# A change to a kernel

A Trainium2 kernel in Tile. Each change is traced through the code before it is run; then its result is given, and at the end why.

## The inputs

From the reference program:

~~~python
D_MODEL = 1024
BATCH = 1
SEQ = 1024
DEPTH = 1
N_META = 16
ATT_HEAD_DIM = 64
ATT_HEADS = D_MODEL // 128
ATT_WIDTH = ATT_HEADS * ATT_HEAD_DIM
Q_BLOCK = 128
SSM_WIDTH = D_MODEL // 2
SSM_GROUP_CH = 16
SSM_GROUPS = SSM_WIDTH // SSM_GROUP_CH
SSM_STATE = 64
DT_MIN = 0.001
DT_MAX = 0.1
IN_COLS = 3 * ATT_WIDTH + SSM_WIDTH + 2 * D_MODEL
MOE_GROUPS = 4
EXPERTS_PER_GROUP = 8
N_EXPERTS = MOE_GROUPS * EXPERTS_PER_GROUP
INNER_TOP_K = 2
EXPERT_FF = D_MODEL // 2
MOE_BLOCK = 128
RMS_EPS = 1e-6
NEG_BIG = -1e30
kernel_name = "hybrid_stickbreak_s5_hmoe_block"
_drawn_inputs = setup_inputs
def setup_inputs(seed: int = 0) -> dict:
    key = jax.random.key(seed)
    ks = jax.random.split(key, 32)
    nrm = jax.random.normal
    f32 = jnp.float32
    D, G, P, C, S = D_MODEL, SSM_GROUPS, SSM_STATE, SSM_GROUP_CH, SSM_WIDTH
    lam_im0 = math.pi * jnp.arange(P, dtype=f32)
    return {
        "x": nrm(ks[0], (BATCH, SEQ, D), f32),
        "meta_tokens": nrm(ks[1], (N_META, D), f32),
        "norm_mix_g": 1.0 + 0.01 * nrm(ks[2], (DEPTH, D), f32),
        "w_in": nrm(ks[3], (DEPTH, D, IN_COLS), f32) * D ** -0.5,
        "ssm_lambda_re": -0.5 + 0.01 * nrm(ks[4], (DEPTH, G, P), f32),
        "ssm_lambda_im": lam_im0 + 0.01 * nrm(ks[5], (DEPTH, G, P), f32),
        "ssm_log_dt": jax.random.uniform(ks[6], (DEPTH, G), f32, math.log(DT_MIN), math.log(DT_MAX)),
        "ssm_b_re": nrm(ks[7], (DEPTH, G, P, C), f32) * (2 * C) ** -0.5,
        "ssm_b_im": nrm(ks[8], (DEPTH, G, P, C), f32) * (2 * C) ** -0.5,
        "ssm_c_re": nrm(ks[9], (DEPTH, G, C, P), f32) * P ** -0.5,
        "ssm_c_im": nrm(ks[10], (DEPTH, G, C, P), f32) * P ** -0.5,
        "ssm_d": nrm(ks[11], (DEPTH, S), f32),
        "ssm_glu_w": nrm(ks[12], (DEPTH, S, S), f32) * S ** -0.5,
        "ssm_glu_b": 0.01 * nrm(ks[13], (DEPTH, S), f32),
        "w_branch_attn": nrm(ks[14], (DEPTH, ATT_WIDTH, D), f32) * ATT_WIDTH ** -0.5,
        "w_branch_ssm": nrm(ks[15], (DEPTH, S, D), f32) * S ** -0.5,
        "w_out": nrm(ks[16], (DEPTH, D, D), f32) * D ** -0.5,
        "norm_ffn_g": 1.0 + 0.01 * nrm(ks[17], (DEPTH, D), f32),
        "router_group_w": nrm(ks[18], (DEPTH, D, MOE_GROUPS), f32) * D ** -0.5,
        "router_group_b": 0.01 * nrm(ks[19], (DEPTH, MOE_GROUPS), f32),
        "router_expert_w": nrm(ks[20], (DEPTH, D, N_EXPERTS), f32) * D ** -0.5,
        "router_expert_b": 0.01 * nrm(ks[21], (DEPTH, N_EXPERTS), f32),
        "expert_w1": nrm(ks[22], (DEPTH, N_EXPERTS, D, EXPERT_FF), f32) * D ** -0.5,
        "expert_w3": nrm(ks[23], (DEPTH, N_EXPERTS, D, EXPERT_FF), f32) * D ** -0.5,
        "expert_w2": nrm(ks[24], (DEPTH, N_EXPERTS, EXPERT_FF, D), f32) * EXPERT_FF ** -0.5,
        "norm_final_g": 1.0 + 0.01 * nrm(ks[25], (D,), f32),
    }
def setup_inputs(seed=0):
    import zlib
    import numpy as np
    out = dict(_drawn_inputs(seed))
    spreads = {}
    factors = {'meta_tokens': 4.266,
     'norm_mix_g': 3.888,
     'ssm_lambda_re': 8.0,
     'ssm_glu_b': 7.956,
     'norm_ffn_g': 2.861,
     'router_group_b': 3.491,
     'router_expert_b': 4.307,
     'norm_final_g': 5.606}
    for name, (base, spread) in spreads.items():
        noise = np.random.default_rng([zlib.crc32(name.encode()), seed]).standard_normal(out[name].shape)
        drawn = base * np.exp(spread * noise) if base else spread * noise
        out[name] = jnp.asarray(drawn.astype(out[name].dtype))
    for name, factor in factors.items():
        out[name] = (out[name] * factor).astype(out[name].dtype)
    return out
~~~

## The kernel

This version passes the check below. Parts that the changes do not touch are left out, as marked.

~~~python
import math
from contextlib import ExitStack
import numpy as np
import concourse.bass as bass
import concourse.tile as tile
from concourse import mybir
from concourse._compat import with_exitstack
from concourse.masks import make_identity
F32 = mybir.dt.float32
F32R = mybir.dt.float32r
BF = mybir.dt.bfloat16
I32 = mybir.dt.int32
AF = mybir.ActivationFunctionType
OP = mybir.AluOpType
PSUM = bass.MemoryType.PSUM
DRAM = bass.MemoryType.DRAM
D = 1024
S = 1024
NM = 16
L = S + NM
NT = S // 128
KD = D // 128
HD = 64
G = 32
CH = 16
T = 8
NCH = L // T
NE = 32
FF = 512
EPS = 1e-6
BIG = 1.0e30
RN = 12582912.0
OOB = 1 << 24
SSM_STEPS = 26
CH3 = ((0, 352), (352, 696), (696, 1040))
CH2 = ((NM, NM + 512), (NM + 512, L))
def _f(ap):
    return ap.bitcast(F32)
def weave(main, fill, n_main, n_fill):
    done = 0
    for k in range(n_main):
        next(main, None)
        while done * n_main < (k + 1) * n_fill:
            next(fill, None)
            done += 1
def drain(*gens):
    for g in gens:
        for _ in g:
            pass
@with_exitstack
def tile_block(ctx, tc, i, out):
    nc = tc.nc
    V, A, P = nc.vector, nc.scalar, nc.gpsimd
    def pool(c, name, bufs=1, side=None, **kw):
        return c.enter_context(tc.tile_pool(name=name, bufs=bufs, side=side, reuse_waits="tile", **kw))
    def bcast(src, n):
        return bass.AP(tensor=src.tensor, offset=src.offset, ap=[[0, 128], [1, n]])
    con = pool(ctx, "con")
    dr = pool(ctx, "dr", space=DRAM)
    ident = con.tile([128, 128], F32, name="ident")
    make_identity(nc, ident)
    u_d = dr.tile([512, T, NCH], F32, name="u_d")
    y_d = dr.tile([512, T, 128], F32, name="y_d")
    attn_d = dr.tile([512, S], F32, name="attn_d")
    gate_d = dr.tile([2 * D, S], F32, name="gate_d")
    h2_d = dr.tile([S, D], F32, name="h2_d")
    hn_d = dr.tile([S, D], F32, name="hn_d")
    tab_d = dr.tile([1024, NE * 4], I32, name="tab_d")
    ye_d = dr.tile([2 * S, D], F32, name="ye_d")
    def split(h, l, src, heng=None, leng=None):
        (A if heng is None else heng).copy(h, src)
        (V if leng is None else leng).tensor_sub(l, src, _f(h))
    def rstd(p, r, ss, n):
        a = p.tile([128, 1], F32, name="rs_a")
        b = p.tile([128, 1], F32, name="rs_b")
        t = p.tile([128, 1], I32, name="rs_t")
        V.tensor_scalar(a[:n], ss[:n], 1.0 / D, EPS, op0=OP.mult, op1=OP.add)
        V.tensor_scalar(t[:n], a[:n].bitcast(I32), 1, None, op0=OP.logical_shift_right)
        V.tensor_scalar(r[:n].bitcast(I32), t[:n], -1.0, 1597463007.0, op0=OP.mult, op1=OP.add)
        for _ in range(4):
            V.scalar_tensor_tensor(b[:n], r[:n], a[:n], r[:n], op0=OP.mult, op1=OP.mult)
            V.tensor_scalar(b[:n], b[:n], -0.5, 1.5, op0=OP.mult, op1=OP.add)
            V.tensor_mul(r[:n], r[:n], b[:n])
    def norm(p, dst, x, g, n=128):
        ss = p.tile([128, 1], F32, name="ss")
        r = p.tile([128, 1], F32, name="rs_r")
        A.activation(dst[:n], x[:n], AF.Square, accum_out=ss[:n])
        rstd(p, r, ss, n)
        V.scalar_tensor_tensor(dst[:n], x[:n], r[:n], g[:n], op0=OP.mult, op1=OP.mult)
    def mm3(ps, wh, wl, xh, xl, first, last):
        nc.tensor.matmul(ps, lhsT=wh, rhs=xh, start=first, stop=False)
        nc.tensor.matmul(ps, lhsT=wh, rhs=xl, start=False, stop=False)
        nc.tensor.matmul(ps, lhsT=wl, rhs=xh, start=False, stop=last)
    with ExitStack() as ca:
        ps = pool(ca, "ps", space=PSUM)
        cw = ExitStack()
        wp = pool(cw, "wp", side="right")
        def load_w(srcs):
            r = wp.tile([128, 8, 128], F32, name="wr", bufs=3)
            k0 = 0
            for s in srcs:
                n = s.shape[1]
                nc.sync.dma_start(r[:, k0:k0 + n, :], s)
                k0 += n
            h = wp.tile([128, 8, 128], F32R, name="wh", bufs=2)
            l = wp.tile([128, 8, 128], F32R, name="wl", bufs=2)
            split(h[:, :k0], l[:, :k0], r[:, :k0])
            return h, l
        win = i["w_in"].rearrange("(k p) c -> p k c", p=128)
        gb = con.tile([128, 4], F32, name="glb")
        nc.scalar.dma_start(gb, i["glu_b"])
        ei = con.tile([128, 128], I32, name="ei")
# ... lines 113 to 115 left out
        with ExitStack() as cx:
            xp = pool(cx, "xp")
            xh = xp.tile([128, KD, L], F32R, name="xh")
            xl = xp.tile([128, KD, L], F32R, name="xl")
            gp = pool(cx, "gp", bufs=2)
            def proj(col, chunks, evac):
                h, l = load_w([win[:, :, col:col + 128]])
                for n0, n1 in chunks:
                    t = ps.tile([128, 512], F32, name="mm", bufs=3)
                    for k in range(KD):
                        mm3(t[:, :n1 - n0], h[:, k, :], l[:, k, :], xh[:, k, n0:n1], xl[:, k, n0:n1], k == 0, k == KD - 1)
                    evac(t, n0, n1)
                    yield
            def gates(ms):
                for m in ms:
                    gt = gp.tile([128, S], F32, name="gt")
                    def ev_g(t, n0, n1):
                        A.activation(gt[:, n0 - NM:n1 - NM], t[:, :n1 - n0], AF.Sigmoid)
                    yield from proj(2048 + m * 128, CH2, ev_g)
                    nc.sync.dma_start(gate_d[m * 128:m * 128 + 128, :], gt)
            with ExitStack() as c1:
                p = pool(c1, "n1", bufs=2)
                g = p.tile([128, D], F32, name="g", bufs=1)
                nc.scalar.dma_start(g, bcast(i["norm_mix_g"], D))
                def norms():
                    for t in range(NT + 1):
                        n, c0 = (128, NM + (t - 1) * 128) if t else (NM, 0)
                        x = p.tile([128, D], F32, name="x", bufs=3)
                        nc.sync.dma_start(x[:n], i["x"][(t - 1) * 128:t * 128, :] if t else i["meta"])
                        xn = p.tile([128, D], F32, name="xn")
                        norm(p, xn, x, g, n)
                        for hf in range(2):
                            tp = ps.tile([128, 4, 128], F32, name="tr", bufs=2)
                            for q in range(4):
                                k = hf * 4 + q
                                nc.tensor.transpose(tp[:, q, :n], xn[:n, k * 128:k * 128 + 128], ident[:n, :n])
                            ks = slice(hf * 4, hf * 4 + 4)
                            split(xh[:, ks, c0:c0 + n], xl[:, ks, c0:c0 + n], tp[:, :, :n])
                        yield
                def ssm_in():
                    for b in range(4):
                        ut = p.tile([128, T, NCH], F32, name="ut")
                        def ev_u(t, n0, n1):
                            A.copy(ut[:, :, n0 // T:n1 // T], t[:, :n1 - n0].rearrange("p (c t) -> p t c", t=T))
                        yield from proj(1536 + b * 128, CH3, ev_u)
                        nc.sync.dma_start(u_d[b * 128:b * 128 + 128], ut)
                drain(norms())
                drain(ssm_in())
            gen = gates(range(16))
            with ExitStack() as c2:
                weave(ssm(tc, pool(c2, "ssm"), ps, i, ident, u_d, y_d, bcast), gen, SSM_STEPS, 20)
            with ExitStack() as c3:
                ap = pool(c3, "att", bufs=2)
                st = {}
                drain(att_proj(tc, ap, ps, proj, ident, 0, st))
                for hp in range(4):
                    fill = att_proj(tc, ap, ps, proj, ident, hp + 1, st) if hp < 3 else gen
                    weave(att_pair(tc, ap, ps, ident, hp, st, attn_d), fill, 8, 8)
                    if hp < 3:
                        drain(fill)
            drain(gen)
        with ExitStack() as c4:
            mp = pool(c4, "mp")
            mh = mp.tile([128, KD, S], F32R, name="mh")
            ml = mp.tile([128, KD, S], F32R, name="ml")
            with ExitStack() as c5:
                sp = pool(c5, "sp", side="right")
                sh = sp.tile([128, 4, S], F32R, name="sh")
                sl = sp.tile([128, 4, S], F32R, name="sl")
                with ExitStack() as c6:
                    p = pool(c6, "glu", bufs=2)
                    yh = p.tile([128, 4, S], F32R, name="yh", bufs=1)
                    yl = p.tile([128, 4, S], F32R, name="yl", bufs=1)
                    yd = y_d.rearrange("f t c -> f (t c)")
                    for k in range(4):
                        y = p.tile([128, S], F32, name="y", bufs=3)
                        nc.sync.dma_start(y, yd[k * 128:k * 128 + 128, :])
                        split(yh[:, k], yl[:, k], y)
                    wg = i["glu_w"].rearrange("(k p) c -> p k c", p=128)
                    for m in range(4):
                        y = p.tile([128, S], F32, name="y", bufs=3)
                        nc.sync.dma_start(y, yd[m * 128:m * 128 + 128, :])
                        h, l = load_w([wg[:, :, m * 128:m * 128 + 128]])
                        st = p.tile([128, S], F32, name="st", bufs=1)
                        for q in range(2):
                            t = ps.tile([128, 512], F32, name="mm", bufs=3)
                            c = slice(q * 512, q * 512 + 512)
                            for k in range(4):
                                mm3(t, h[:, k, :], l[:, k, :], yh[:, k, c], yl[:, k, c], k == 0, k == 3)
                            sg = p.tile([128, 512], F32, name="sg")
                            A.activation(sg, t, AF.Sigmoid, bias=gb[:, m:m + 1])
                            V.tensor_mul(st.rearrange("p (c t) -> p t c", t=T)[:, q * 4:q * 4 + 4, :],
                                         sg.rearrange("p (t c) -> p t c", t=4),
                                         y[:, c].rearrange("p (t c) -> p t c", t=4))
                        split(sh[:, m], sl[:, m], st)
                p = pool(c5, "br", bufs=2)
                ah = p.tile([128, 4, S], F32R, name="ah", bufs=1)
                al = p.tile([128, 4, S], F32R, name="al", bufs=1)
                for k in range(4):
                    a = p.tile([128, S], F32, name="a", bufs=2)
                    nc.sync.dma_start(a, attn_d[k * 128:k * 128 + 128, :])
                    split(ah[:, k], al[:, k], a)
                wa = i["w_branch_attn"].rearrange("(k p) c -> p k c", p=128)
                wb = i["w_branch_ssm"].rearrange("(k p) c -> p k c", p=128)
                for m in range(KD):
                    h, l = load_w([wa[:, :, m * 128:m * 128 + 128], wb[:, :, m * 128:m * 128 + 128]])
                    ga = p.tile([128, S], F32, name="ga")
                    gb = p.tile([128, S], F32, name="gb")
                    nc.sync.dma_start(ga, gate_d[m * 128:m * 128 + 128, :])
                    nc.sync.dma_start(gb, gate_d[D + m * 128:D + m * 128 + 128, :])
                    for q in range(2):
                        c = slice(q * 512, q * 512 + 512)
                        t = ps.tile([128, 512], F32, name="mm", bufs=3)
                        for k in range(4):
                            mm3(t, h[:, k, :], l[:, k, :], ah[:, k, c], al[:, k, c], k == 0, k == 3)
                        t2 = ps.tile([128, 512], F32, name="qk", bufs=2)
                        for k in range(4):
                            mm3(t2, h[:, 4 + k, :], l[:, 4 + k, :], sh[:, k, c], sl[:, k, c], k == 0, k == 3)
                        V.tensor_mul(ga[:, c], ga[:, c], t)
                        V.tensor_mul(gb[:, c], gb[:, c], t2)
                        P.tensor_add(ga[:, c], ga[:, c], gb[:, c])
                        split(mh[:, m, c], ml[:, m, c], ga[:, c])
            cw.close()
            rp = pool(ctx, "raw", side="right")
            def raw(src, shape):
                r = rp.tile(shape, F32, name="r", bufs=6)
                nc.sync.dma_start(r, src)
                return r
            rt = out_proj(tc, c4, pool, ps, i, ident, mh, ml, h2_d, hn_d, tab_d, norm, split, bcast, con, raw)
    moe(tc, ctx, pool, i, ident, rt, hn_d, ye_d, tab_d, h2_d, norm, split, bcast, con, out, raw)
def ssm(tc, p, ps, i, ident, u_d, y_d, bcast):
    nc = tc.nc
    V, A, P = nc.vector, nc.scalar, nc.gpsimd
    def W(name, shape=(128, G), dt=F32, bufs=1):
        return p.tile(list(shape), dt, name=name, bufs=bufs)
    lr, li, ld = W("lr"), W("li"), W("ld")
    nc.scalar.dma_start(lr, i["lam_re"])
    nc.scalar.dma_start(li, i["lam_im"])
    nc.scalar.dma_start(ld, bcast(i["log_dt"], G))
    sg, nsg = W("sgn", (128, 1)), W("nsgn", (128, 1))
    V.memset(sg[0:64], 1.0)
    V.memset(sg[64:128], -1.0)
    V.tensor_scalar(nsg, sg, -1.0, None, op0=OP.mult)
    def rnd(o, x, scale):
        V.tensor_scalar(o, x, scale, RN, op0=OP.mult, op1=OP.add)
        V.tensor_scalar(o, o, -RN, None, op0=OP.add)
    def exp(o, x):
        k, q, a, c, e = W("ek"), W("eq"), W("ea"), W("ec"), W("ee", dt=I32)
        V.tensor_scalar(c, x, -87.0, 88.0, op0=OP.max, op1=OP.min)
        rnd(k, c, 1.0 / math.log(2))
        V.scalar_tensor_tensor(q, k, -0.693359375, c, op0=OP.mult, op1=OP.add)
        V.scalar_tensor_tensor(q, k, 2.12194440054690583e-4, q, op0=OP.mult, op1=OP.add)
        V.tensor_scalar(a, q, 1 / 5040.0, None, op0=OP.mult)
        for f in (1 / 720.0, 1 / 120.0, 1 / 24.0, 1 / 6.0, 0.5, 1.0):
            V.scalar_tensor_tensor(a, a, f, q, op0=OP.add, op1=OP.mult)
        V.tensor_scalar(a, a, 1.0, None, op0=OP.add)
        V.tensor_scalar(k, k, 127.0, 8388608.0, op0=OP.add, op1=OP.mult)
        V.tensor_copy(e, k)
        V.tensor_mul(o, a, _f(e))
    dt, th, z, mag = W("dt"), W("th"), W("z"), W("mag")
    exp(dt, ld)
    V.tensor_mul(th, li, dt)
    V.tensor_mul(z, lr, dt)
    exp(mag, z)
    k, q, s, c, q2, m = W("k"), W("q"), W("s"), W("c"), W("q2"), W("m_")
# ... lines 281 to 292 left out
    V.scalar_tensor_tensor(s, s, 1.0, q, op0=OP.add, op1=OP.mult)
# ... lines 294 to 296 left out
    V.tensor_scalar(c, c, 1.0, None, op0=OP.add)
# ... lines 298 to 303 left out
    Lr, Li = W("Lr", (128, T + 1, G)), W("Li", (128, T + 1, G))
    V.memset(Lr[:, 0], 1.0)
    V.memset(Li[:, 0], 0.0)
    V.tensor_mul(Lr[:, 1], mag, c)
    V.tensor_mul(Li[:, 1], mag, s)
    t1, t2 = W("t1", (128, 4, G)), W("t2", (128, 4, G))
    n = 1
    while n < T:
        a, b = t1[:, :n], t2[:, :n]
        ar, ai = Lr[:, 1:n + 1], Li[:, 1:n + 1]
        br, bi = (x[:, n:n + 1].to_broadcast([128, n, G]) for x in (Lr, Li))
        V.tensor_mul(a, ai, bi)
        V.tensor_mul(b, ar, br)
# ... lines 317 to 320 left out
        n *= 2
    d8 = W("d8")
    V.tensor_mul(d8, mag, mag)
    V.tensor_mul(d8, d8, d8)
    V.tensor_mul(d8, d8, d8)
    wr, wi, wt = W("wr"), W("wi"), W("wt")
    for _ in range(3):
        V.tensor_mul(wt, s, s)
        V.tensor_mul(wr, c, c)
        V.tensor_mul(wi, c, s)
        V.tensor_sub(c, wr, wt)
        V.tensor_scalar(s, wi, 2.0, None, op0=OP.mult)
    den, nr, fr, fi = W("den"), W("nr"), W("fr"), W("fi")
# ... lines 334 to 336 left out
    V.tensor_add(den, den, nr)
    V.tensor_scalar(nr, Lr[:, 1], -1.0, None, op0=OP.add)
    V.tensor_mul(fr, nr, lr)
    V.tensor_mul(a, Li[:, 1], li)
    V.tensor_add(fr, fr, a)
    V.tensor_mul(fi, Li[:, 1], lr)
    V.tensor_mul(a, nr, li)
    V.tensor_sub(fi, fi, a)
# ... lines 345 to 351 left out
    X, X2, C1, C2, BA, BB, u1 = (W(n, (128, G, CH)) for n in ("X", "X2", "C1", "C2", "BA", "BB", "u1"))
    for x, x2, src in ((X, X2, i["b"]), (C1, C2, i["c"])):
        nc.scalar.dma_start(x, src)
        nc.scalar.dma_start(x2[0:64], src[64:128])
        nc.scalar.dma_start(x2[64:128], src[0:64])
    dd = W("dd", (CH, G))
    nc.scalar.dma_start(dd, i["d_skip"])
    def b16(t):
        return t[:, :, None].to_broadcast([128, G, CH])
    V.tensor_scalar(X2, X2, nsg, None, op0=OP.mult)
    V.tensor_mul(BA, X, b16(fr))
    P.tensor_mul(u1, X2, b16(fi))
    V.tensor_add(BA, BA, u1)
    V.tensor_mul(BB, X2, b16(fr))
    P.tensor_mul(u1, X, b16(fi))
    V.tensor_sub(BB, BB, u1)
    V.tensor_scalar(C1, C1, sg, None, op0=OP.mult)
    V.tensor_scalar(C2, C2, -1.0, None, op0=OP.mult)
    N = NCH - 1
    for blk in range(4):
        gs = slice(8 * blk, 8 * blk + 8)
        def bj(t, n):
            return t[:, gs, None, :].to_broadcast([128, 8, n, CH])
        def lj(t, n, rev=False):
            v = t[:, 0:n, gs]
            if rev:
                v = v[:, ::-1, :]
            return v.rearrange("p j g -> p g j")[:, :, :, None].to_broadcast([128, 8, n, CH])
        yield
        RC, RS = W("RC", (128, 8, N)), W("RS", (128, 8, N))
        V.memset(RC[:, :, 0:1], 1.0)
# ... lines 383 to 407 left out
        E = W("E", (128, 8, 128))
        for g0 in (0, 4):
            tp = ps.tile([128, 4, 128], F32, name="tr", bufs=2)
# ... lines 411 to 413 left out
        KP = W("KP", (CH, 8, 2, 128))
        P.memset(KP[:, :, 0], 0.0)
        for g0 in (0, 4):
            tp = ps.tile([128, 4, 128], F32, name="tr", bufs=2)
# ... lines 418 to 424 left out
        M = W("M", (128, 8, 128))
# ... lines 426 to 429 left out
        U = W("U", (128, 8, NCH), bufs=2)
# ... lines 431 to 435 left out
        for g0, g1 in ((0, 3), (3, 6), (6, 8)):
            bp = ps.tile([128, 3, N], F32, name="qk", bufs=2)
# ... lines 438 to 443 left out
        V.scalar_tensor_tensor(R, m, sg, R, op0=OP.mult, op1=OP.add)
# ... lines 445 to 451 left out
        V.scalar_tensor_tensor(R, m, nsg, R, op0=OP.mult, op1=OP.add)
        yield
        Y = W("Y", (128, 8, 128), bufs=1)
        for h in range(2):
            yp = ps.tile([128, 4, 128], F32, name="mm", bufs=3)
# ... lines 457 to 464 left out
            V.tensor_mul(qq, qq, yp)
            A.activation(qq, qq, AF.Sigmoid, scale=2 * math.sqrt(2 / math.pi))
            V.tensor_mul(Y[:, h * 4:h * 4 + 4], qq, yp)
        for ti in range(T):
            nc.sync.dma_start(bass.AP(tensor=y_d.tensor, offset=y_d.offset + blk * 128 * S + ti * 128,
                                        ap=[[S, CH], [CH * S, 8], [1, 128]]), Y[ti * CH:ti * CH + CH])
def att_proj(tc, p, ps, proj, ident, hp, st):
    nc = tc.nc
    V, A, P = nc.vector, nc.scalar, nc.gpsimd
    if True:
        qs = [p.tile([128, S], F32R, name="qs", bufs=3) for _ in range(2)]
        k1 = [p.tile([128, L], F32R, name="kh", bufs=3) for _ in range(2)]
        k2 = [p.tile([128, L], F32R, name="kl", bufs=3) for _ in range(2)]
        vf = p.tile([128, L], F32, name="vf", bufs=1)
        def ev_q(t, n0, n1):
            n, m = n1 - n0, n0 - NM
            for e in range(2):
                a, b = slice(64 * e, 64 * e + 64), slice(64 - 64 * e, 128 - 64 * e)
                A.copy(qs[e][a, m:m + n], t[a, :n])
                V.tensor_sub(qs[e][b, m:m + n], t[a, :n], _f(qs[e][a, m:m + n]))
        def ev_k(t, n0, n1):
            n = n1 - n0
            for e in range(2):
                a, b = slice(64 * e, 64 * e + 64), slice(64 - 64 * e, 128 - 64 * e)
                A.copy(k1[e][a, n0:n1], t[a, :n])
                A.copy(k1[e][b, n0:n1], t[a, :n])
                V.tensor_sub(k2[e][a, n0:n1], t[a, :n], _f(k1[e][a, n0:n1]))
                V.tensor_sub(k2[e][b, n0:n1], t[a, :n], _f(k1[e][a, n0:n1]))
        def ev_v(t, n0, n1):
            A.copy(vf[:, n0:n1], t[:, :n1 - n0])
        yield from proj(hp * 128, CH2, ev_q)
        yield from proj(512 + hp * 128, CH3, ev_k)
        yield from proj(1024 + hp * 128, CH3, ev_v)
        Vt = p.tile([128, 9, 2, 2, HD], F32R, name="V", bufs=2)
        for t0 in (0, 4, 8):
            ts = range(t0, min(9, t0 + 4))
            tp = ps.tile([128, 4, 2, HD], F32, name="tr", bufs=2)
            n = 128 if t0 < 8 else NM
            for kt in ts:
                c0 = NM + kt * 128 if kt < 8 else 0
                nc.tensor.transpose(tp[:n, kt - t0].rearrange("p a b -> p (a b)"), vf[:, c0:c0 + n], ident)
            m = len(ts)
            A.copy(Vt[:n, t0:t0 + m, :, 0, :], tp[:n, :m])
            V.tensor_sub(Vt[:n, t0:t0 + m, :, 1, :], tp[:n, :m], _f(Vt[:n, t0:t0 + m, :, 0, :]))
        st[hp] = qs, k1, k2, Vt
def att_pair(tc, p, ps, ident, hp, st, attn_d):
    nc = tc.nc
    V, A, P = nc.vector, nc.scalar, nc.gpsimd
    qs, k1, k2, Vt = st[hp]
    if True:
        for e in range(2):
            ao = p.tile([64, S], F32, name="ao", bufs=1)
            for j in range(4):
                wts = []
                for qi in (2 * j, 2 * j + 1):
                    W = NM + 128 * (qi + 1)
                    be = p.tile([128, L], F32, name="be", bufs=3)
                    pr = p.tile([128, L], F32, name="pr", bufs=2)
                    nch = (W + 511) // 512
                    step = -(-W // nch // 8) * 8
                    for c0 in range(0, W, step):
                        c1 = min(W, c0 + step)
                        z = ps.tile([128, 512], F32, name="qk", bufs=2)
                        q = qs[e][:, qi * 128:qi * 128 + 128]
# ... lines 529 to 538 left out
                po = ps.tile([128, 256], F32, name="pv", bufs=1)
                q1 = 2 * j + 1
                items = [(8, 2)] + [(kt, 2) for kt in range(q1)] + [(q1, 1)]
                for b0 in range(0, len(items), 2):
                    blk = items[b0:b0 + 2]
                    tp = ps.tile([128, 2, 2, 128], F32, name="tr", bufs=2)
                    wh = p.tile([128, 2, 2, 128], F32R, name="wth", bufs=3)
                    wl = p.tile([128, 2, 2, 128], F32R, name="wtl", bufs=3)
# ... lines 547 to 556 left out
                    for n, s, q in reg:
                        A.copy(wh[:n, s, q], tp[:n, s, q])
                        V.tensor_sub(wl[:n, s, q], tp[:n, s, q], _f(wh[:n, s, q]))
                    for s, (kt, nq) in enumerate(blk):
                        n = 128 if kt < 8 else NM
                        for r, t in enumerate((wh, wl)):
                            nc.tensor.matmul(po[:, (2 - nq) * 128:256], lhsT=Vt[:n, kt, e].rearrange("p a b -> p (a b)"),
                                             rhs=t[:n, s, 2 - nq:2].rearrange("p a b -> p (a b)"),
                                             start=(b0 + s == 0 and r == 0), stop=(b0 + s == len(items) - 1 and r == 1),
                                             skip_group_check=True)
                A.copy(ao[:, j * 256:j * 256 + 256], po[64:128, :])
                V.tensor_add(ao[:, j * 256:j * 256 + 256], po[0:64, :], ao[:, j * 256:j * 256 + 256])
                if j == 3:
                    nc.sync.dma_start(attn_d[(2 * hp + e) * 64:(2 * hp + e) * 64 + 64, :], ao)
                yield
def out_proj(tc, c4, pool, ps, i, ident, mh, ml, h2_d, hn_d, tab_d, norm, split, bcast, con, raw):
    nc = tc.nc
    V, A, P = nc.vector, nc.scalar, nc.gpsimd
    p = pool(c4, "op", bufs=2)
    wo = i["w_out"].rearrange("(k p) c -> p k c", p=128)
    W = []
    for ku in range(4):
        r = raw(wo[:, ku * 2:ku * 2 + 2, :], [128, 2, D])
        h = p.tile([128, 2, D], F32R, name="woh", bufs=4)
        l = p.tile([128, 2, D], F32R, name="wol", bufs=4)
        split(h, l, r)
        W.append((h, l))
    tri = con.tile([128, 128], BF, name="tri")
    ones = con.tile([128, 128], BF, name="ones")
    V.memset(ones, 1.0)
    P.affine_select(out=tri, in_=ones, pattern=[[1, 128]], base=0, channel_multiplier=-1, compare_op=OP.is_gt, fill=0.0)
    ie = con.tile([128, NE], F32, name="ie")
    P.iota(ie, pattern=[[1, NE]], base=-64, channel_multiplier=0, allow_small_or_imprecise_dtypes=True)
    eg = con.tile([128, 4, 8], F32, name="eg")
    P.iota(eg, pattern=[[1, 4], [0, 8]], base=-64, channel_multiplier=0, allow_small_or_imprecise_dtypes=True)
    rb = con.tile([128, 36], F32, name="rb")
    nc.scalar.dma_start(rb, bcast(i["router_b"], 36))
    rw = con.tile([128, KD, 36], F32, name="rw")
    nc.scalar.dma_start(rw, i["router_w"].rearrange("(k p) c -> p k c", p=128))
    g2 = p.tile([128, D], F32, name="g2", bufs=1)
    nc.scalar.dma_start(g2, bcast(i["norm_ffn_g"], D))
    OH = con.tile([128, NT, NE], BF, name="OH")
    tok = con.tile([128, NT, 2], I32, name="tok")
    P.iota(tok, pattern=[[128, NT], [S, 2]], base=0, channel_multiplier=1)
    for t in range(NT):
            ts = slice(t * 128, t * 128 + 128)
            h2 = p.tile([128, D], F32, name="h2")
            nc.sync.dma_start(h2, i["x"][ts, :])
            os = [ps.tile([128, 512], F32, name="mm", bufs=3) for _ in range(2)]
# ... lines 606 to 615 left out
            hn = p.tile([128, D], F32, name="hn")
            norm(p, hn, h2, g2)
            nc.sync.dma_start(hn_d[ts, :], hn)
            hT = p.tile([128, KD, 128], F32, name="hT", bufs=1)
            for q in range(2):
                tp = ps.tile([128, 4, 128], F32, name="tr", bufs=2)
# ... lines 622 to 624 left out
            lp = ps.tile([128, 512], F32, name="qk", bufs=2)
# ... lines 626 to 628 left out
    lp = ps.tile([128, 512], F32, name="qk", bufs=2)
    for t in range(NT):
        nc.tensor.matmul(lp[:, :NE], lhsT=ones, rhs=OH[:, t], start=(t == 0), stop=(t == NT - 1))
    ov = con.tile([128, NE], F32, name="ov")
    cum = con.tile([128, NE], F32, name="cum")
    one = con.tile([128, NE], F32, name="one")
    nov = con.tile([128, 1], I32, name="nov")
    V.memset(one, 1.0)
    V.tensor_scalar(ov, lp[:, :NE], 1.0 / 128, -1.0 / 128 - 127.0 / 256, op0=OP.mult, op1=OP.add)
    V.tensor_scalar(ov, ov, RN, None, op0=OP.add)
    V.tensor_scalar(ov, ov, -RN, 0.0, op0=OP.add, op1=OP.max)
    V.tensor_tensor_scan(cum, one, ov, 0.0, op0=OP.mult, op1=OP.add)
    V.tensor_copy(nov, cum[:, NE - 1:NE])
    tab = con.tile([128, NE, 4], I32, name="tab")
    nc.sync.dma_start(tab, tab_d[0:128].rearrange("p (e w) -> p e w", w=4))
    return dict(tab=tab, ov=ov, cum=cum, nov=nov)
def route(nc, p, ps, t, lp, rb, ie, eg, tri, ones, OH, tok, tab_d):
    V, A, P = nc.vector, nc.scalar, nc.gpsimd
    def w(name, n, dt=F32):
        return p.tile([128, n], dt, name=name)
    lg = w("lg", 36)
    V.tensor_add(lg, lp[:, :36], rb)
    gl, el = lg[:, 0:4], lg[:, 4:36]
# ... lines 652 to 654 left out
    def first_max(vals, ids, n, mcol, c):
        V.tensor_reduce(mcol, vals, axis=mybir.AxisListType.X, op=OP.max)
        V.tensor_scalar(cd[:, :n], vals, mcol, -64.0, op0=OP.is_equal, op1=OP.mult)
        V.tensor_add(cd[:, :n], cd[:, :n], ids)
        V.tensor_reduce(c, cd[:, :n], axis=mybir.AxisListType.X, op=OP.min)
        V.tensor_scalar(c, c, 64.0, None, op0=OP.add)
# ... lines 661 to 664 left out
    V.tensor_tensor(em, el, pen, op=OP.min)
    first_max(em, ie, NE, mx[:, 1:2], c)
    V.tensor_scalar(oh1, ie, c, None, op0=OP.is_equal)
    V.scalar_tensor_tensor(em, oh1, -4 * BIG, em, op0=OP.mult, op1=OP.add)
    first_max(em, ie, NE, mx[:, 2:3], c)
    V.tensor_scalar(oh2, ie, c, None, op0=OP.is_equal)
# ... lines 671 to 675 left out
    A.activation(sb, dl, AF.Sigmoid, scale=-1.0)
# ... lines 677 to 682 left out
    rp = ps.tile([128, 512], F32, name="qk", bufs=2)
# ... lines 684 to 689 left out
        V.scalar_tensor_tensor(cd, pf, 64.0, oh, op0=OP.add, op1=OP.mult, accum_out=df[:, k:k + 1])
# ... lines 691 to 698 left out
        P.indirect_dma_start(out=rows, out_offset=bass.IndirectOffsetOnAxis(ap=di[:, k:k + 1], axis=0), in_=pay, in_offset=None)
def moe(tc, ctx, pool, i, ident, rt, hn_d, ye_d, tab_d, h2_d, norm, split, bcast, con, out, raw):
    nc = tc.nc
    V, A, P = nc.vector, nc.scalar, nc.gpsimd
    tab = rt["tab"]
    IO = bass.IndirectOffsetOnAxis
    with ExitStack() as c:
        ps = pool(c, "psb", space=PSUM)
        p = pool(c, "ex", bufs=2)
        xg = [p.tile([128, D], F32, name=f"xg{b}", bufs=1) for b in range(3)]
# ... lines 709 to 714 left out
        def unit(src, shape):
            nonlocal cnt
            r = raw(src, shape)
            h = p.tile(shape, F32R, name="h", bufs=5)
            l = p.tile(shape, F32R, name="l", bufs=5)
            split(h, l, r, leng=P if cnt % 6 == 2 else V)
            cnt += 1
            return h, l
        for e in range(NE):
# ... lines 724 to 726 left out
            xh = p.tile([128, KD, 128], F32R, name="xh")
            xl = p.tile([128, KD, 128], F32R, name="xl")
            for q in range(2):
                tp = ps.tile([128, 4, 128], F32, name="tr", bufs=2)
# ... lines 731 to 733 left out
            a1 = ps.tile([128, 512], F32, name="a1", bufs=2)
            a3 = ps.tile([128, 512], F32, name="a3", bufs=2)
# ... lines 736 to 743 left out
            s = p.tile([128, FF], F32, name="s")
# ... lines 745 to 747 left out
            hh = p.tile([128, 4, 128], F32R, name="hh")
            hl = p.tile([128, 4, 128], F32R, name="hl")
            tp = ps.tile([128, 4, 128], F32, name="tr", bufs=2)
# ... lines 751 to 753 left out
            y = p.tile([128, D], F32, name="y")
            o = [ps.tile([128, 512], F32, name=f"o{n}", bufs=1) for n in range(2)]
# ... lines 756 to 768 left out
    with ExitStack() as c:
        nov = nc.values_load(rt["nov"][0:1, 0:1], min_val=0, max_val=15)
        ps = pool(c, "psc", space=PSUM)
        p = pool(c, "ov")
        it = p.tile([128, 1], F32, name="it")
        V.memset(it, 0.0)
        pid = p.tile([128, 1], F32, name="pid")
        P.iota(pid, pattern=[[0, 1]], base=0, channel_multiplier=1, allow_small_or_imprecise_dtypes=True)
        ie = p.tile([128, 8], F32, name="kk")
        P.iota(ie, pattern=[[128, 8]], base=0, channel_multiplier=1, allow_small_or_imprecise_dtypes=True)
        with tc.For_i(0, nov, 1):
            cm, cn = p.tile([128, NE], F32, name="cm"), p.tile([128, NE], F32, name="cn")
            sc, si = p.tile([128, 24], F32, name="sc"), p.tile([128, 24], I32, name="si")
# ... lines 782 to 795 left out
            te = p.tile([128, 4], I32, name="te")
            P.indirect_dma_start(out=te, out_offset=None, in_=tab_d.rearrange("s (e w) -> (s e) w", w=4),
                                 in_offset=IO(ap=si[:, 2:3], axis=0))
            x = p.tile([128, D], F32, name="x")
# ... lines 800 to 802 left out
            a1, a3 = p.tile([128, KD, FF], F32, name="a1"), p.tile([128, KD, FF], F32, name="a3")
            a2 = p.tile([128, 4, D], F32, name="a2")
# ... lines 805 to 811 left out
            xT = p.tile([128, KD, 128], F32, name="xT")
            for q in range(2):
                tp = ps.tile([128, 4, 128], F32, name="tr")
# ... lines 815 to 817 left out
            o1, o3 = ps.tile([128, FF], F32, name="o1"), ps.tile([128, FF], F32, name="o3")
# ... lines 819 to 821 left out
            s = p.tile([128, FF], F32, name="s")
# ... lines 823 to 825 left out
            tp = ps.tile([128, 4, 128], F32, name="tr")
            for k in range(4):
                nc.tensor.transpose(tp[:, k], s[:, k * 128:k * 128 + 128], ident)
            hT = p.tile([128, 4, 128], F32, name="hT")
            V.tensor_copy(hT, tp)
            y = p.tile([128, D], F32, name="y")
            for n in range(2):
                o = ps.tile([128, 512], F32, name="o")
# ... lines 834 to 838 left out
    with ExitStack() as c:
        p = pool(c, "fin", bufs=3)
        g = p.tile([128, D], F32, name="gf", bufs=1)
        nc.scalar.dma_start(g, bcast(i["norm_final_g"], D))
        for t in range(NT):
            ts = slice(t * 128, t * 128 + 128)
            h = p.tile([128, D], F32, name="h")
            a = p.tile([128, D], F32, name="a")
            b = p.tile([128, D], F32, name="b")
# ... lines 848 to 852 left out
            y = p.tile([128, D], F32, name="y")
# ... lines 854 to 856 left out
    def cat(a, b, ax=0):
        return np.concatenate([a, b], axis=ax)
# ... lines 859 to 884 left out
def kernel(**inputs):
# ... lines 886 to 889 left out
    for name, a in _layout(inputs).items():
        a = np.ascontiguousarray(a)
        arrays[f"in_{name}_dram"] = a
        aps[name] = nc.dram_tensor(f"in_{name}_dram", a.shape, mybir.dt.from_np(a.dtype), kind="ExternalInput").ap()
    o = nc.dram_tensor("out_0_dram", (1, S, D), F32, kind="ExternalOutput").ap()
# ... lines 895 to 899 left out
~~~

## The check

Each version is built for the chip and then run in the instruction-level simulator with its race detector on. The run must end, and the outputs must be finite and agree with the reference within bounds. A version can fail by a data race, a semaphore race, a deadlock, NaN or inf, wrong values, a read of memory that it has not written, or a refusal by the build. The simulator fills memory that was never written with NaN and refuses most reads of bytes that still belong to an earlier tile. Tile gives a tile its slot at its first write; tiles of one tag take their slots in the order in which the code first writes them, while other ready work may be reordered; a deadlock over slots is found when the kernel is built. The race detector takes semaphore waits and drains, with what follows from them, as order. Queue order serves between TensorE's matmuls and transposes, except in the row-tile case below; on another engine it does not order a compute instruction's write after an earlier compute instruction's read, whatever the distance. It also counts as data races, when nothing orders them, two engines on one PSUM bank and 32-partition quadrant, reads included; two matmuls from different row tiles of one tiling mode into one bank and quadrant; and two Pool instructions in which different Q7 cores both read or both write the same 16 partitions, the cores being counted from each operand's start partition. A wait on an engine's compute instruction covers its earlier compute instructions. Most reads of SBUF or PSUM bytes last written under another tensor's name are refused, padding included.

## Change 1, to the kernel above

~~~diff
--- before.py
+++ after.py
@@ -31,7 +31,7 @@
 BIG = 1.0e30
 RN = 12582912.0
 OOB = 1 << 24
-SSM_STEPS = 26
+SSM_STEPS = 24
 CH3 = ((0, 352), (352, 696), (696, 1040))
 CH2 = ((NM, NM + 512), (NM + 512, L))
 def _f(ap):
@@ -66,6 +66,7 @@
     h2_d = dr.tile([S, D], F32, name="h2_d")
     hn_d = dr.tile([S, D], F32, name="hn_d")
     tab_d = dr.tile([1024, NE * 4], I32, name="tab_d")
+    s_d = dr.tile([512, S], F32, name="s_d")
     ye_d = dr.tile([2 * S, D], F32, name="ye_d")
     def split(h, l, src, heng=None, leng=None):
         (A if heng is None else heng).copy(h, src)
@@ -96,7 +97,7 @@
         cw = ExitStack()
         wp = pool(cw, "wp", side="right")
         def load_w(srcs):
-            r = wp.tile([128, 8, 128], F32, name="wr", bufs=3)
+            r = wp.tile([128, 8, 128], F32, name="wr", bufs=2)
             k0 = 0
             for s in srcs:
                 n = s.shape[1]
@@ -128,93 +129,78 @@
                     yield
             def gates(ms):
                 for m in ms:
-                    gt = gp.tile([128, S], F32, name="gt")
                     def ev_g(t, n0, n1):
-                        A.activation(gt[:, n0 - NM:n1 - NM], t[:, :n1 - n0], AF.Sigmoid)
+                        gt = gp.tile([128, 512], F32, name="gt")
+                        A.activation(gt, t, AF.Sigmoid)
+                        nc.sync.dma_start(gate_d[m * 128:m * 128 + 128, n0 - NM:n1 - NM], gt)
                     yield from proj(2048 + m * 128, CH2, ev_g)
-                    nc.sync.dma_start(gate_d[m * 128:m * 128 + 128, :], gt)
-            with ExitStack() as c1:
-                p = pool(c1, "n1", bufs=2)
-                g = p.tile([128, D], F32, name="g", bufs=1)
-                nc.scalar.dma_start(g, bcast(i["norm_mix_g"], D))
-                def norms():
-                    for t in range(NT + 1):
-                        n, c0 = (128, NM + (t - 1) * 128) if t else (NM, 0)
-                        x = p.tile([128, D], F32, name="x", bufs=3)
-                        nc.sync.dma_start(x[:n], i["x"][(t - 1) * 128:t * 128, :] if t else i["meta"])
-                        xn = p.tile([128, D], F32, name="xn")
-                        norm(p, xn, x, g, n)
-                        for hf in range(2):
-                            tp = ps.tile([128, 4, 128], F32, name="tr", bufs=2)
-                            for q in range(4):
-                                k = hf * 4 + q
-                                nc.tensor.transpose(tp[:, q, :n], xn[:n, k * 128:k * 128 + 128], ident[:n, :n])
-                            ks = slice(hf * 4, hf * 4 + 4)
-                            split(xh[:, ks, c0:c0 + n], xl[:, ks, c0:c0 + n], tp[:, :, :n])
-                        yield
-                def ssm_in():
-                    for b in range(4):
-                        ut = p.tile([128, T, NCH], F32, name="ut")
-                        def ev_u(t, n0, n1):
-                            A.copy(ut[:, :, n0 // T:n1 // T], t[:, :n1 - n0].rearrange("p (c t) -> p t c", t=T))
-                        yield from proj(1536 + b * 128, CH3, ev_u)
-                        nc.sync.dma_start(u_d[b * 128:b * 128 + 128], ut)
-                drain(norms())
-                drain(ssm_in())
             gen = gates(range(16))
             with ExitStack() as c2:
-                weave(ssm(tc, pool(c2, "ssm"), ps, i, ident, u_d, y_d, bcast), gen, SSM_STEPS, 20)
+                par = pool(c2, "par")
+                with ExitStack() as c1:
+                    p = pool(c1, "n1", bufs=2)
+                    g = p.tile([128, D], F32, name="g", bufs=1)
+                    nc.scalar.dma_start(g, bcast(i["norm_mix_g"], D))
+                    def norms():
+                        for t in range(NT + 1):
+                            n, c0 = (128, NM + (t - 1) * 128) if t else (NM, 0)
+                            x = p.tile([128, D], F32, name="x", bufs=3)
+                            nc.sync.dma_start(x[:n], i["x"][(t - 1) * 128:t * 128, :] if t else i["meta"])
+                            xn = p.tile([128, D], F32, name="xn")
+                            norm(p, xn, x, g, n)
+                            for hf in range(2):
+                                tp = ps.tile([128, 4, 128], F32, name="tr", bufs=2)
+                                for q in range(4):
+                                    k = hf * 4 + q
+                                    nc.tensor.transpose(tp[:, q, :n], xn[:n, k * 128:k * 128 + 128], ident[:n, :n])
+                                ks = slice(hf * 4, hf * 4 + 4)
+                                split(xh[:, ks, c0:c0 + n], xl[:, ks, c0:c0 + n], tp[:, :, :n])
+                            yield
+                    def ssm_in():
+                        for b in range(4):
+                            ut = p.tile([128, T, NCH], F32, name="ut")
+                            def ev_u(t, n0, n1):
+                                A.copy(ut[:, :, n0 // T:n1 // T], t[:, :n1 - n0].rearrange("p (c t) -> p t c", t=T))
+                            yield from proj(1536 + b * 128, CH3, ev_u)
+                            nc.sync.dma_start(u_d[b * 128:b * 128 + 128], ut)
+                    prep = {}
+                    drain(norms())
+                    sp_ = ssm_prep(tc, par, i, bcast, prep)
+                    weave(ssm_in(), sp_, 12, 12)
+                    drain(sp_)
+                with ExitStack() as c1:
+                    sm = ssm(tc, pool(c1, "ssm"), ps, ident, u_d, y_d, prep)
+                    weave(sm, gen, SSM_STEPS, 18)
+                    drain(sm)
+            with ExitStack() as c2:
+                gl = glu(tc, pool(c2, "glu", bufs=2), ps, i, load_w, mm3, split, gb, y_d, s_d)
+                weave(gl, gen, 8, 4)
+                drain(gl)
             with ExitStack() as c3:
                 ap = pool(c3, "att", bufs=2)
                 st = {}
                 drain(att_proj(tc, ap, ps, proj, ident, 0, st))
                 for hp in range(4):
-                    fill = att_proj(tc, ap, ps, proj, ident, hp + 1, st) if hp < 3 else gen
-                    weave(att_pair(tc, ap, ps, ident, hp, st, attn_d), fill, 8, 8)
+                    pair = att_pair(tc, ap, ps, ident, hp, st, attn_d)
                     if hp < 3:
-                        drain(fill)
+                        fill = att_proj(tc, ap, ps, proj, ident, hp + 1, st)
+                        weave(pair, fill, 8, 9)
+                    else:
+                        weave(pair, gen, 8, 8)
+                    drain(pair)
             drain(gen)
         with ExitStack() as c4:
             mp = pool(c4, "mp")
             mh = mp.tile([128, KD, S], F32R, name="mh")
             ml = mp.tile([128, KD, S], F32R, name="ml")
             with ExitStack() as c5:
-                sp = pool(c5, "sp", side="right")
-                sh = sp.tile([128, 4, S], F32R, name="sh")
-                sl = sp.tile([128, 4, S], F32R, name="sl")
-                with ExitStack() as c6:
-                    p = pool(c6, "glu", bufs=2)
-                    yh = p.tile([128, 4, S], F32R, name="yh", bufs=1)
-                    yl = p.tile([128, 4, S], F32R, name="yl", bufs=1)
-                    yd = y_d.rearrange("f t c -> f (t c)")
+                p = pool(c5, "br", bufs=2, side="right")
+                ah, al, sh, sl = (p.tile([128, 4, S], F32R, name=n, bufs=1) for n in ("ah", "al", "sh", "sl"))
+                for src, h, l in ((s_d, sh, sl), (attn_d, ah, al)):
                     for k in range(4):
-                        y = p.tile([128, S], F32, name="y", bufs=3)
-                        nc.sync.dma_start(y, yd[k * 128:k * 128 + 128, :])
-                        split(yh[:, k], yl[:, k], y)
-                    wg = i["glu_w"].rearrange("(k p) c -> p k c", p=128)
-                    for m in range(4):
-                        y = p.tile([128, S], F32, name="y", bufs=3)
-                        nc.sync.dma_start(y, yd[m * 128:m * 128 + 128, :])
-                        h, l = load_w([wg[:, :, m * 128:m * 128 + 128]])
-                        st = p.tile([128, S], F32, name="st", bufs=1)
-                        for q in range(2):
-                            t = ps.tile([128, 512], F32, name="mm", bufs=3)
-                            c = slice(q * 512, q * 512 + 512)
-                            for k in range(4):
-                                mm3(t, h[:, k, :], l[:, k, :], yh[:, k, c], yl[:, k, c], k == 0, k == 3)
-                            sg = p.tile([128, 512], F32, name="sg")
-                            A.activation(sg, t, AF.Sigmoid, bias=gb[:, m:m + 1])
-                            V.tensor_mul(st.rearrange("p (c t) -> p t c", t=T)[:, q * 4:q * 4 + 4, :],
-                                         sg.rearrange("p (t c) -> p t c", t=4),
-                                         y[:, c].rearrange("p (t c) -> p t c", t=4))
-                        split(sh[:, m], sl[:, m], st)
-                p = pool(c5, "br", bufs=2)
-                ah = p.tile([128, 4, S], F32R, name="ah", bufs=1)
-                al = p.tile([128, 4, S], F32R, name="al", bufs=1)
-                for k in range(4):
-                    a = p.tile([128, S], F32, name="a", bufs=2)
-                    nc.sync.dma_start(a, attn_d[k * 128:k * 128 + 128, :])
-                    split(ah[:, k], al[:, k], a)
+                        a = p.tile([128, S], F32, name="ga")
+                        nc.sync.dma_start(a, src[k * 128:k * 128 + 128, :])
+                        split(h[:, k], l[:, k], a)
                 wa = i["w_branch_attn"].rearrange("(k p) c -> p k c", p=128)
                 wb = i["w_branch_ssm"].rearrange("(k p) c -> p k c", p=128)
                 for m in range(KD):
@@ -243,7 +229,7 @@
                 return r
             rt = out_proj(tc, c4, pool, ps, i, ident, mh, ml, h2_d, hn_d, tab_d, norm, split, bcast, con, raw)
     moe(tc, ctx, pool, i, ident, rt, hn_d, ye_d, tab_d, h2_d, norm, split, bcast, con, out, raw)
-def ssm(tc, p, ps, i, ident, u_d, y_d, bcast):
+def ssm_prep(tc, p, i, bcast, out):
     nc = tc.nc
     V, A, P = nc.vector, nc.scalar, nc.gpsimd
     def W(name, shape=(128, G), dt=F32, bufs=1):
@@ -274,9 +260,11 @@
         V.tensor_mul(o, a, _f(e))
     dt, th, z, mag = W("dt"), W("th"), W("z"), W("mag")
     exp(dt, ld)
+    yield
     V.tensor_mul(th, li, dt)
     V.tensor_mul(z, lr, dt)
     exp(mag, z)
+    yield
     k, q, s, c, q2, m = W("k"), W("q"), W("s"), W("c"), W("q2"), W("m_")
     rnd(k, th, 1 / math.pi)
     p1 = np.float32(3.140625)
@@ -301,6 +289,7 @@
     V.tensor_scalar(m, m, -2.0, 1.0, op0=OP.mult, op1=OP.add)
     V.tensor_mul(s, s, m)
     V.tensor_mul(c, c, m)
+    yield
     Lr, Li = W("Lr", (128, T + 1, G)), W("Li", (128, T + 1, G))
     V.memset(Lr[:, 0], 1.0)
     V.memset(Li[:, 0], 0.0)
@@ -330,6 +319,7 @@
         V.tensor_mul(wi, c, s)
         V.tensor_sub(c, wr, wt)
         V.tensor_scalar(s, wi, 2.0, None, op0=OP.mult)
+    yield
     den, nr, fr, fi = W("den"), W("nr"), W("fr"), W("fi")
     a, b, e = t1[:, 0], t2[:, 0], t2[:, 1]
     V.tensor_mul(den, lr, lr)
@@ -349,6 +339,7 @@
         V.tensor_sub(e, t, e)
         V.tensor_mul(e, e, a)
         V.tensor_add(t, b, e)
+    yield
     X, X2, C1, C2, BA, BB, u1 = (W(n, (128, G, CH)) for n in ("X", "X2", "C1", "C2", "BA", "BB", "u1"))
     for x, x2, src in ((X, X2, i["b"]), (C1, C2, i["c"])):
         nc.scalar.dma_start(x, src)
@@ -367,6 +358,14 @@
     V.tensor_sub(BB, BB, u1)
     V.tensor_scalar(C1, C1, sg, None, op0=OP.mult)
     V.tensor_scalar(C2, C2, -1.0, None, op0=OP.mult)
+    out.update(c=c, s=s, Lr=Lr, Li=Li, d8=d8, BA=BA, BB=BB, C1=C1, C2=C2, sg=sg, nsg=nsg, dd=dd)
+def ssm(tc, p, ps, ident, u_d, y_d, prep):
+    nc = tc.nc
+    V, A, P = nc.vector, nc.scalar, nc.gpsimd
+    c, s, Lr, Li, d8, BA, BB, C1, C2, sg, nsg, dd = (
+        prep[n] for n in ("c", "s", "Lr", "Li", "d8", "BA", "BB", "C1", "C2", "sg", "nsg", "dd"))
+    def W(name, shape=(128, G), dt=F32, bufs=1):
+        return p.tile(list(shape), dt, name=name, bufs=bufs)
     N = NCH - 1
     for blk in range(4):
         gs = slice(8 * blk, 8 * blk + 8)
@@ -468,13 +467,42 @@
         for ti in range(T):
             nc.sync.dma_start(bass.AP(tensor=y_d.tensor, offset=y_d.offset + blk * 128 * S + ti * 128,
                                         ap=[[S, CH], [CH * S, 8], [1, 128]]), Y[ti * CH:ti * CH + CH])
+def glu(tc, p, ps, i, load_w, mm3, split, gb, y_d, s_d):
+    nc = tc.nc
+    V, A, P = nc.vector, nc.scalar, nc.gpsimd
+    yh = p.tile([128, 4, S], F32R, name="yh", bufs=1)
+    yl = p.tile([128, 4, S], F32R, name="yl", bufs=1)
+    yd = y_d.rearrange("f t c -> f (t c)")
+    for k in range(4):
+        y = p.tile([128, S], F32, name="y", bufs=3)
+        nc.sync.dma_start(y, yd[k * 128:k * 128 + 128, :])
+        split(yh[:, k], yl[:, k], y)
+    yield
+    wg = i["glu_w"].rearrange("(k p) c -> p k c", p=128)
+    for m in range(4):
+        y = p.tile([128, S], F32, name="y", bufs=3)
+        nc.sync.dma_start(y, yd[m * 128:m * 128 + 128, :])
+        h, l = load_w([wg[:, :, m * 128:m * 128 + 128]])
+        st = p.tile([128, S], F32, name="st")
+        for q in range(2):
+            t = ps.tile([128, 512], F32, name="mm", bufs=3)
+            c = slice(q * 512, q * 512 + 512)
+            for k in range(4):
+                mm3(t, h[:, k, :], l[:, k, :], yh[:, k, c], yl[:, k, c], k == 0, k == 3)
+            sg = p.tile([128, 512], F32, name="sg")
+            A.activation(sg, t, AF.Sigmoid, bias=gb[:, m:m + 1])
+            V.tensor_mul(st.rearrange("p (c t) -> p t c", t=T)[:, q * 4:q * 4 + 4, :],
+                         sg.rearrange("p (t c) -> p t c", t=4),
+                         y[:, c].rearrange("p (t c) -> p t c", t=4))
+            yield
+        nc.sync.dma_start(s_d[m * 128:m * 128 + 128, :], st)
 def att_proj(tc, p, ps, proj, ident, hp, st):
     nc = tc.nc
     V, A, P = nc.vector, nc.scalar, nc.gpsimd
     if True:
-        qs = [p.tile([128, S], F32R, name="qs", bufs=3) for _ in range(2)]
-        k1 = [p.tile([128, L], F32R, name="kh", bufs=3) for _ in range(2)]
-        k2 = [p.tile([128, L], F32R, name="kl", bufs=3) for _ in range(2)]
+        qs = [p.tile([128, S], F32R, name="qs", bufs=4) for _ in range(2)]
+        k1 = [p.tile([128, L], F32R, name="kh", bufs=4) for _ in range(2)]
+        k2 = [p.tile([128, L], F32R, name="kl", bufs=4) for _ in range(2)]
         vf = p.tile([128, L], F32, name="vf", bufs=1)
         def ev_q(t, n0, n1):
             n, m = n1 - n0, n0 - NM
@@ -513,7 +541,6 @@
     qs, k1, k2, Vt = st[hp]
     if True:
         for e in range(2):
-            ao = p.tile([64, S], F32, name="ao", bufs=1)
             for j in range(4):
                 wts = []
                 for qi in (2 * j, 2 * j + 1):
@@ -564,10 +591,10 @@
                                              rhs=t[:n, s, 2 - nq:2].rearrange("p a b -> p (a b)"),
                                              start=(b0 + s == 0 and r == 0), stop=(b0 + s == len(items) - 1 and r == 1),
                                              skip_group_check=True)
-                A.copy(ao[:, j * 256:j * 256 + 256], po[64:128, :])
-                V.tensor_add(ao[:, j * 256:j * 256 + 256], po[0:64, :], ao[:, j * 256:j * 256 + 256])
-                if j == 3:
-                    nc.sync.dma_start(attn_d[(2 * hp + e) * 64:(2 * hp + e) * 64 + 64, :], ao)
+                ao = p.tile([64, 256], F32, name="ao")
+                A.copy(ao, po[64:128, :])
+                V.tensor_add(ao, po[0:64, :], ao)
+                nc.sync.dma_start(attn_d[(2 * hp + e) * 64:(2 * hp + e) * 64 + 64, j * 256:j * 256 + 256], ao)
                 yield
 def out_proj(tc, c4, pool, ps, i, ident, mh, ml, h2_d, hn_d, tab_d, norm, split, bcast, con, raw):
     nc = tc.nc
~~~

### Trace

1. Hunks, in order.
 - `SSM_STEPS` goes from 26 to 24.
 - DRAM tile `s_d` [512, S] is added.
 - `wr` goes from 3 to 2 buffers.
 - `gates` takes a [128, 512] `gt` per chunk and stores it inside `ev_g`.
 - Pool `par` is added. `norms` and `ssm_in` move under `c2`, and `ssm_in` is now woven with the new `ssm_prep`.
 - `ssm` takes the `prep` dictionary and is woven 24:18 with `gen`, then drained.
 - `glu` becomes a generator woven 8:4, and its result goes through `s_d`.
 - Attention is woven 8:9, and `pair` is drained.
 - `br` moves to the right side and loads `s_d` and `attn_d` under tag `ga`.
 - `ssm_prep` gains five yields and ends in `out.update(...)`.
 - `qs`, `kh` and `kl` go from 3 to 4 buffers.
 - `ao` becomes [64, 256] per step.

2. `wr` with 2 buffers: is any `r` held long? `load_w` finishes with `r` in `split(h[:, :k0], l[:, :k0], r[:, :k0])`, before it returns. Two slots only limit prefetch.

3. `gt`: do the shapes agree? `CH2` is (16, 528) and (528, 1040), both 512 wide, so `A.activation(gt, t, AF.Sigmoid)` reads a full written PSUM bank. The stores land in columns 0..511 and 512..1023. Every byte of a gate row is written by the end of `gen`.

4. Gate step count: `gates(range(16))` has 32 yields. The uses are 18 in `ssm`, 4 in `glu` and 8 at hp 3, which is 30. `drain(gen)` runs the other two before `xp` closes. No step is lost here.

5. `wh`/`wl` have two slots while `glu` and `gates` alternate. Could a slot be wanted while its old tile still has readers later in the code?
 - In `weave(gl, gen, 8, 4)` fills occur at k = 0, 2, 4, 6.
 - At k=0, gate m=9 loads. At k=1, glu m=0 loads. At k=2, glu m=0 finishes and gate 9 finishes.
 - At k=3, glu m=1 loads. At k=4, glu m=1 finishes and gate 10 loads. At k=5, glu m=2 loads.
 - At most two are live, so each new load follows the last reader of a freed slot.

6. The same question of lost tails applies to every `weave`, because code after a generator's last yield needs one more `next`.
 - `glu` yields 1 + 8 = 9 times. Its last store, `nc.sync.dma_start(s_d[...], st)`, follows the ninth yield. `weave` gives 8 calls and `drain(gl)` completes it.
 - `att_proj` yields 2 + 3 + 3 = 8 times, then builds `Vt` and sets `st[hp]`. The weave 8:9 gives nine fills. The loop `while done * 8 < (k + 1) * 9` at k=7 runs until done is 9, so the tail runs.
 - `att_pair` yields after each store, and `drain(pair)` follows.
 - `ssm` is drained by `drain(sm)`.

7. `weave(ssm_in(), sp_, 12, 12)` is the remaining one. `ssm_in` runs b = 0..3. For each b it does `yield from proj(1536 + b * 128, CH3, ev_u)`, with one yield per chunk after `evac(t, n0, n1)`, and then `nc.sync.dma_start(u_d[b * 128:b * 128 + 128], ut)`.
 - `CH3` has 3 chunks, so there are 12 yields.
 - `for k in range(n_main): next(main, None)` makes 12 calls.
 - Calls 1..3 are b=0's chunks. Call 4 issues the store of `u_d[0:128]` and then b=1's first chunk. Call 7 stores [128:256]. Call 10 stores [256:384].
 - Call 12 is b=3's third chunk and stops at that yield. The store of `u_d[384:512]` needs call 13.

8. Does any line make call 13? The next line is `drain(sp_)`, which drains only the `ssm_prep` generator. The `ssm_in()` object has no name and is dropped when `weave` returns, which closes it at the yield without running the store. Before the change, `drain(ssm_in())` ran it to the end. So rows 384..511 of `u_d` are never written in this version.

9. Who reads those rows? `ssm` takes `u_d` and fills `U` for each blk of 4. The load itself is among lines left out. The grouping is fixed by `gs = slice(8 * blk, 8 * blk + 8)`, where 8 groups of 16 channels make 128 rows, and by the matching store offset `blk * 128 * S` into `y_d`. Block 3 therefore needs channels 384..511. No other line writes `u_d`. The read takes never-written DRAM, which the simulator holds as NaN. Unless the run stops at that read, that NaN would go through the block's matmuls to `Y`, `y_d`, `glu` and every output.

10. Prep values: `sp_` has 5 yields and gets 12 calls, so `out.update` has run before `prep[...]` is read. `par` outlives `c1`. The names `m`, `i` and `bcast` are no longer in `ssm`'s scope. `R`'s operand `m` must be wider than the old 32-column tile, so it is bound in left-out lines; nothing more can be said of it.

11. Space in the attention phase, printed tags, bytes per partition.
 - Growth: `qs` +4096, `kh` +4160, `kl` +4160.
 - Reduction: `wr` -4096, `gt` -4096, `ao` -2048. The net is about +2.1 KiB.
 - Sum: 24576 (`wp`) + 66560 (`xp`) + 4096 (`gp`) + 107392 (`att`) = 202624, plus a little `con`.
 - The Trainium skill gives about 208 KiB usable (212992), so roughly 10 KiB remains for `con` and unprinted tags. No refusal follows from the printed lines.
 - `br` on the right: `wp` 24576 + 65536 + 16384, with `mp` 65536 on the left, which fits. `br` closes before `cw.close()`, so the right-hand order holds.

12. Engines in `ao`: ScalarE copies from PSUM to SBUF. VectorE then adds one PSUM and one SBUF input, and the Trainium skill's limit of one PSUM tensor input is kept. `po` partitions 64..127 are read as before.

13. Weighing: the missing store is certain on every schedule, since no instruction for it is emitted, and nothing else found competes. The build should go through because `u_d` has other writers. The run is then expected to fail at block 3's read of unwritten `u_d` rows. The failure may be reported as the NaN that fills them, but it is first of all a read of memory never written.

Verdict before the run: it reads memory that it has not written, or goes out of bounds (chance of passing: 4 in 100).

### Result

The version produced NaN or inf.

~~~text
NonfiniteError: u_d_65 has 16640 nan elements, 100%
~~~

## Trying a fix

Steps 7 to 9 found it. The 16640 NaN elements in `u_d_65` equal 16 channels x 8 groups x 130 chunks, likely one load of block 3's `U`; 100% fits the never-issued store of `u_d[384:512]`. The generator needs a name and a drain.

~~~diff
--- before.py
+++ after.py
@@ -167,6 +167,7 @@
                     drain(norms())
                     sp_ = ssm_prep(tc, par, i, bcast, prep)
-                    weave(ssm_in(), sp_, 12, 12)
-                    drain(sp_)
+                    si_ = ssm_in()
+                    weave(si_, sp_, 12, 12)
+                    drain(si_, sp_)
                 with ExitStack() as c1:
                     sm = ssm(tc, pool(c1, "ssm"), ps, ident, u_d, y_d, prep)
~~~

The drain makes call 13, which stores `u_d[384:512]` while pool `n1` is still open, so block 3 reads written rows. It adds one DMA and no tile. The other woven generators are drained or get their tail call. The failing version had already been built, so names and slots held there; the remaining risk is a race or a wrong value in `glu`, attention or the `br` stage, hidden by the NaN. Chance of passing: 85 in 100.

The patched version passed the check.

The pass confirms that the missing store was the only fault the check met; the patched version was not run on a chip. The patch cures the fault: the thirteenth `next` issues the store, and the twelve woven calls stay as they were, so no overlap of the change is given up. A first count of 13 in that `weave` would make the same call, untested. Only the mapping of the message to `U`'s load rests on left-out lines.

## Why change 1 failed

The deciding rule comes from the code: work that stands after a generator's last yield is issued only by one more `next`, and neither the twelve calls of `weave` nor `drain(sp_)` gives `ssm_in()` that call. Before change 1, `drain(ssm_in())` ran it to its end. A chip would be harmed too: no instruction writes those rows, so block 3 would compute on leftover DRAM contents (not run).

The trace in hindsight. Steps 7 and 8 decided it, and they hold. Step 13 put the unwritten read first and added that the NaN in it might be what is reported, which is how the result came. Step 9 rested on the unprinted load of `U`; the 100% figure supports its mapping of block 3 to rows 384 to 511. Step 6's count for `att_proj` recounts correctly, so no drain of `fill` was needed in the patched version. Its pass settles the space doubt of step 11 and the unseen binding of `m` in step 10 in favour of the change.

To carry over. When a generator is advanced a fixed number of times, count its yields and check whether work after the last yield, such as a store, still gets its extra `next`.
